# A change to a kernel

A Trainium2 kernel in raw Bass. Each change is traced through the code before it is run; then its result is given, and at the end why.

## The inputs

From the reference program:

~~~python
D_MODEL = 1024
BATCH = 1
SEQ = 256
DEPTH = 1
DEC_BATCH = 8
DEC_SEQ = 1
PAST_LEN = 2048
PAGE_SIZE = 128
D_MIX = D_MODEL
DA = D_MIX // 2
H_A = 8
BH = DA // H_A
DB = D_MIX - DA
H_B = 4
DV = DB // H_B
DK = DV // 2
GATE_RANK = 16
GATE_TAU = 16.0
GLA_CHUNK = 64
CONV_W = 4
C_RG = 8.0
IN_COLS = 2 * DA + 2 * H_B * DK + 2 * DB + GATE_RANK
N_EXPERTS = 32
TOP_K = 4
D_FF = D_MODEL
SWIGLU_ALPHA = 1.702
SWIGLU_LIMIT = 7.0
MOE_BLOCK = 128
N_META = 16
EPS = 1e-6
kernel_name = 'hymba_rglru_gla_moe_step'
_drawn_inputs = setup_inputs
def setup_inputs(seed: int = 0) -> dict:
    key = jax.random.key(seed)
    ks = iter(jax.random.split(key, 40))
    nrm = lambda shape, scale: scale * jax.random.normal(next(ks), shape, jnp.float32)
    a_base = jax.random.uniform(next(ks), (DEPTH, DA), jnp.float32, 0.9, 0.999) ** (1.0 / C_RG)
    lam = jnp.log(a_base) - jnp.log1p(-a_base)
    return {
        'x_prompt': nrm((BATCH, SEQ, D_MODEL), 1.0),
        'x_sample': nrm((DEC_BATCH, DEC_SEQ, D_MODEL), 1.0),
        'state_conv': nrm((DEPTH, DEC_BATCH, CONV_W - 1, DA), 1.0),
        'state_lru': nrm((DEPTH, DEC_BATCH, DA), 0.5),
        'state_gla': nrm((DEPTH, DEC_BATCH, H_B, DK, DV), 0.5),
        'meta': nrm((N_META, D_MODEL), 1.0),
        'g_mix': 1.0 + nrm((DEPTH, D_MODEL), 0.02),
        'w_in': nrm((DEPTH, D_MODEL, IN_COLS), D_MODEL ** -0.5),
        'conv_w': nrm((DEPTH, CONV_W, DA), CONV_W ** -0.5),
        'conv_b': nrm((DEPTH, DA), 0.02),
        'w_rg_a': nrm((DEPTH, H_A, BH, BH), BH ** -0.5),
        'b_rg_a': nrm((DEPTH, DA), 0.02),
        'w_rg_x': nrm((DEPTH, H_A, BH, BH), BH ** -0.5),
        'b_rg_x': nrm((DEPTH, DA), 0.02),
        'lam': lam,
        'gn_a': 1.0 + nrm((DEPTH, DA), 0.02),
        'w_gate_up': nrm((DEPTH, GATE_RANK, H_B * DK), GATE_RANK ** -0.5),
        'b_gate': nrm((DEPTH, H_B * DK), 0.1),
        'gn_b': 1.0 + nrm((DEPTH, DV), 0.02),
        'w_out': nrm((DEPTH, D_MIX, D_MODEL), D_MIX ** -0.5),
        'g_ffn': 1.0 + nrm((DEPTH, D_MODEL), 0.02),
        'w_router': nrm((DEPTH, D_MODEL, N_EXPERTS), D_MODEL ** -0.5),
        'b_router': nrm((DEPTH, N_EXPERTS), 0.01),
        'w_gu': nrm((DEPTH, N_EXPERTS, D_MODEL, 2 * D_FF), D_MODEL ** -0.5),
        'b_gu': nrm((DEPTH, N_EXPERTS, 2 * D_FF), 0.02),
        'w_down': nrm((DEPTH, N_EXPERTS, D_FF, D_MODEL), D_FF ** -0.5),
        'b_down': nrm((DEPTH, N_EXPERTS, D_MODEL), 0.02),
        'g_final': 1.0 + nrm((D_MODEL,), 0.02),
    }
def setup_inputs(seed=0):
    import zlib
    import numpy as np
    out = dict(_drawn_inputs(seed))
    spreads = {}
    factors = {'b_rg_a': 5.676, 'b_rg_x': 4.087, 'b_gu': 6.325, 'b_down': 7.29, 'g_final': 3.073}
    for name, (base, spread) in spreads.items():
        noise = np.random.default_rng([zlib.crc32(name.encode()), seed]).standard_normal(out[name].shape)
        drawn = base * np.exp(spread * noise) if base else spread * noise
        out[name] = __import__('jax').numpy.asarray(drawn.astype(out[name].dtype))
    for name, factor in factors.items():
        out[name] = (out[name] * factor).astype(out[name].dtype)
    return out
~~~

## The kernel

This version passes the check below. Parts that the changes do not touch are left out, as marked.

~~~python
import concourse.bass as bass
from concourse import mybir
from contextlib import ExitStack
def hybrid_layer_kernel(nc, A, O):
    fp32 = mybir.dt.float32
    f32r = mybir.dt.float32r
    i32 = mybir.dt.int32
    ALU = mybir.AluOpType
    ACT = mybir.ActivationFunctionType
    AX = mybir.AxisListType
    P = 128
    NM = A["meta"].shape[0]
    SEQ, D = A["x_prompt"].shape[1:]
    NB = A["x_sample"].shape[0]
    TP = NM + SEQ
    NT = TP + NB
    DA = A["state_lru"].shape[2]
    HB, DK, DV = A["state_gla"].shape[2:]
    GR = A["w_gate_up"].shape[1]
    NE, FF = A["w_gu"].shape[1], A["w_down"].shape[2]
    EPS = 1e-6
    CH = 64
    SB = 16
    NCH = SEQ // CH
    NSB = CH // SB
    KD = D // P
    MA = DA // P
    HP = HB // 2
    TC = 3
    TL = NT - 2 * P
    NF = 2 * FF // P
    C_RG, TAU, TOPK = 8.0, 16.0, 4
    ALPHA, LIMIT = 1.702, 7.0
    CLAMP = 40.0
    S = 64
    NV = NE * -(-NT // S)
    NPIECE = 12
    NATIVE = (2, 9)
    GU = list(range(8))
    DN = list(range(8, 12))
    split_gu = [p for p in GU if p not in NATIVE]
    split_dn = [p for p in DN if p not in NATIVE]
    ring_slot = {(p, q): 2 * (n % 2) + q for n, p in enumerate(split_gu + split_dn) for q in range(2)}
    assert len(split_gu + split_dn) % 2 == 0
    TURNS = len(split_gu) % 2 == 1
    def order(p, n, ahead=True, q=1):
        ng, nd = 2 * len(split_gu), 2 * len(split_dn)
        if p in GU:
            before = 0 if isinstance(n, int) and n == 0 else n * (ng + nd) - nd
            return before + 2 * split_gu.index(p) + q + 1
        return (n + 1) * (ng + nd) - nd + (ng if ahead else 0) + 2 * split_dn.index(p) + q + 1
    ctx = ExitStack()
    with ctx:
        sems = {}
        def sem(name):
            if name not in sems:
                sems[name] = ctx.enter_context(nc.semaphore(name))
            return sems[name]
        def sb(stack, name, shape, dt=fp32):
            return stack.enter_context(nc.sbuf_tensor(name, shape, dt))
        raw = sb(ctx, "raw", [P, NPIECE, 2048])
        yacc = sb(ctx, "yacc", [P, TC, D])
        ident = sb(ctx, "ident", [P, P])
        slot_no = sb(ctx, "slot_no", [P, 2 * S])
        ones = sb(ctx, "ones", [P, P])
# ... lines 66 to 71 left out
        G_MIX, CONV_W, CONV_B, BRA, BRX, LAM, GNA, BGATE, GNB = 0, 8, 24, 28, 32, 36, 40, 44, 46
# ... lines 73 to 91 left out
        xr = sb(me, "xr", [P, D])
        Gm = sb(me, "Gm", [P, TC, 2 * S])
        GT = sb(me, "GT", [P, TC * P])
        guS = sb(me, "guS", [S, 2048])
# ... lines 96 to 99 left out
        ps = ctx.enter_context(nc.psum_tensor("ps", [P, 8, 512], fp32))
        def flat(a):
            return a.rearrange("p a n -> p (a n)")
# ... lines 103 to 105 left out
        class Area:
            def __init__(self, ap):
                self.ap, self.at = ap, 0
            def cut(self, *dims):
                n = 1
                for d in dims:
                    n *= d
                got = self.ap[:, self.at:self.at + n]
                self.at += n
                assert self.at <= self.ap.shape[1]
                if len(dims) == 2:
                    got = got.rearrange("p (a b) -> p a b", a=dims[0])
                elif len(dims) == 3:
                    got = got.rearrange("p (a b c) -> p a b c", a=dims[0], b=dims[1])
                return got
# ... lines 121 to 130 left out
        PT = early.cut(NCH + 1, HB, CH)
        XW = TP + 3
# ... lines 133 to 142 left out
        VT = second.cut(NCH + 1, HB * DV)
        KT = second.cut(NCH + 1, HB * DK)
# ... lines 145 to 154 left out
        NO = 3 + NB + 1 + NB
        OT = kflat[:, 1120:1120 + MA * NO].rearrange("p (m n) -> p m n", m=MA)
        OS = kflat[0:NO, 1280:1280 + DA]
# ... lines 158 to 164 left out
        WA = flat(tt)[:, 0:MA * P].rearrange("p (m n) -> p m n", m=MA)
        WX = flat(tt)[:, MA * P:2 * MA * P].rearrange("p (m n) -> p m n", m=MA)
# ... lines 167 to 180 left out
        bdn = yS[0:NE, :]
        GTd = GT[0:NE, :]
        gfin = flat(raw[:, 0:1, :])[:, 0:D]
        yout = flat(raw[:, 1:3, :])[:, 0:TC * D].rearrange("p (c d) -> p c d", c=TC)
# ... lines 185 to 189 left out
        def projections():
            yield "in_lr", lambda k: wlr[:, k, :], GR
            for name, w in (("in_qk", wqk), ("in_v", wvv), ("in_xa", wv[:, 0]), ("in_ya", wv[:, 1]), ("in_g", wv[:, 2])):
                for m in range(4):
                    yield name, (lambda k, w=w, m=m: w[:, k, m * P:(m + 1) * P]), P
        TILES = list(projections())
        N_XA = 13
        VTILES = (5, 6, 7, 8)
        def evacuator(t):
            act = [n for n in range(len(TILES)) if n in VTILES or n >= N_XA]
            return ("proj_act", act.index(t) + 1) if t in act else ("proj_dve", t + 1 - sum(n < t for n in act))
        def e_of(i):
            return i if isinstance(i, int) else i % NE
        @block.sync
        def _(sp):
            def load(dst, src, name):
                sp.dma_start(dst, src).then_inc(sem(name), 16)
# ... lines 207 to 244 left out
            def piece(p, i, first=False):
                if not first:
                    if p in NATIVE:
                        sp.wait_ge(sem(f"native_used{p}"), i)
                    else:
                        sp.wait_ge(sem("hi_made"), order(p, i - 1))
                        sp.wait_ge(sem("lo_made"), order(p, i - 1))
                e = e_of(i)
                if p in GU:
                    src = A["w_gu"][0, bass.ds(e, 1), p * P:(p + 1) * P, :].rearrange("e p n -> (e p) n")
                    load(raw[:, p, :], src, f"piece_in{p}")
                else:
                    r = (p - 8) * 2 * P
                    src = A["w_down"][0, bass.ds(e, 1), r:r + 2 * P, :].rearrange("e (k p) n -> p (e k) n", p=P)
# ... lines 259 to 280 left out
            for p in DN:
                if p in NATIVE:
                    sp.wait_ge(sem(f"native_used{p}"), last - 1)
                else:
                    sp.wait_ge(sem("hi_made"), order(p, last - 2))
                    sp.wait_ge(sem("lo_made"), order(p, last - 2))
# ... lines 287 to 313 left out
        def lags(i, ahead, between):
            n = i if isinstance(i, int) else NE
            return ahead, between and n >= 1, n >= 2
        def ring_free(eng, p, n, ahead, q):
            turn = (p == split_gu[0] and isinstance(n, int) and n == 1) or (p == split_dn[0] and not ahead)
            at = order(p, n, ahead, q) - (2 if turn and TURNS else 4)
            if not isinstance(at, int) or at > 0:
                eng.wait_ge(sem("split_used"), at)
        @block.gpsimd
        def _(pool):
            pool.memset(ident[:, :], 0.0).then_inc(sem("zeroed"), 1)
            pool.memset(ones[:, :], 1.0).then_inc(sem("zeroed"), 1)
            pool.memset(cm[:, :], 1.0).then_inc(sem("zeroed"), 1)
            pool.memset(WA, 0.0).then_inc(sem("zeroed"), 1)
            pool.memset(WX, 0.0).then_inc(sem("zeroed"), 1)
            pool.wait_ge(sem("zeroed"), 5)
            pool.affine_select(out=ident[:, :], in_=ident[:, :], compare_op=ALU.not_equal, fill=1.0,
                               base=0, pattern=[[-1, P]], channel_multiplier=1).then_inc(sem("ident_ready"), 1)
            pool.affine_select(out=cm[:, :], in_=cm[:, :], compare_op=ALU.is_ge, fill=0.0,
# ... lines 333 to 348 left out
            def body(i, ahead=True, between=True):
                if between and lags(i, ahead, between)[1]:
                    pool.wait_ge(sem("gm_hot"), i)
                    pool.tensor_tensor(Gm[:, :, :], Gm[:, :, :], gate[:, :, bass.ds(i - 1, 1)].broadcast_to([P, TC, 2 * S]),
                                       ALU.mult).then_inc(sem("gm_ready"), 1)
            pool.wait_ge(sem("pos_ready"), 1)
            passes(pool, body)
        @block.scalar
        def _(act):
            chain = [0]
            def link(ins):
                chain[0] += 1
                ins.then_inc(sem("act_chain"), 1)
                act.wait_ge(sem("act_chain"), chain[0])
            def row(dst, src, name="par_in"):
                act.dma_start(dst, src).then_inc(sem(name), 16)
            def by_tile(ap):
                return ap.rearrange("a (r c) -> (a r) c", c=P)
# ... lines 367 to 388 left out
            for t in VTILES:
                act.wait_ge(sem("proj_done"), t + 1)
                act.activation(proj[:, t - 1, :], ps[:, t % 4, 0:NT], ACT.Copy).then_inc(sem("proj_act"), 1)
            act.wait_ge(sem("shifted"), 1)
            act.activation(eb, bc[:, :, NM - 1:TP:CH], ACT.Exp).then_inc(sem("decays"), 1)
# ... lines 394 to 400 left out
            for c, (t0, n) in enumerate(chunks):
                act.wait_ge(sem("turned"), c + 1)
                act.activation(VT[0:n, c, :], ps[0:n, 6, :], ACT.Copy).then_inc(sem("vt"), 1)
                act.activation(KT[0:n, c, :], ps[0:n, 7, 0:HB * DK], ACT.Copy).then_inc(sem("vt"), 1)
            for t in range(13, 17):
                act.wait_ge(sem("proj_done"), t + 1)
                act.activation(proj[:, t - 1, :], ps[:, t % 4, 0:NT], ACT.Gelu_apprx_tanh).then_inc(sem("proj_act"), 1)
            for m in range(MA):
                act.wait_ge(sem("rg_done"), 2 * m + 1)
                act.activation(rr[:, m, :], ps[:, 6, 0:NT], ACT.Sigmoid, bias=pv[:, BRA + m:BRA + m + 1]).then_inc(sem("rg_sig"), 1)
                act.wait_ge(sem("rg_done"), 2 * m + 2)
                act.activation(ii[:, m, :], ps[:, 7, 0:NT], ACT.Sigmoid, bias=pv[:, BRX + m:BRX + m + 1]).then_inc(sem("rg_sig"), 1)
            for t in range(17, 21):
                act.wait_ge(sem("proj_done"), t + 1)
                act.activation(proj[:, t - 1, :], ps[:, t % 4, 0:NT], ACT.Silu).then_inc(sem("proj_act"), 1)
            act.wait_ge(sem("log_a"), 1)
            act.activation(aa, rr, ACT.Exp).then_inc(sem("a_ready"), 1)
            act.activation(tt, rr, ACT.Tanh, scale=-1.0).then_inc(sem("a_ready"), 1)
            act.wait_ge(sem("om"), 1)
            act.activation(tt, tt, ACT.Sqrt, scale=2.0).then_inc(sem("om_root"), 1)
            act.wait_ge(sem("var_a"), 1)
            act.activation(aa[:, 0, :], aa[:, 0, :], ACT.Sqrt).then_inc(sem("std_a"), 1)
            act.wait_ge(sem("o_done"), 1)
            act.activation(tt, ps[:, 0:HB, 0:NT], ACT.Square).then_inc(sem("o_sq"), 1)
            act.wait_ge(sem("var_b"), 1)
            act.activation(T3, T3, ACT.Sqrt).then_inc(sem("std_b"), 1)
            for c in range(TC):
                act.wait_ge(sem("h_ready"), 2 * c + 2)
                if c == 0:
                    act.wait_ge(sem("out_mix"), 16 * (1 + NB + 5))
                act.activation(u2[:, c, :], yacc[:, c, :], ACT.Square, accum_out=ssq[:, c:c + 1]).then_inc(sem("ssq"), 1)
            act.wait_ge(sem("var"), 2)
            act.activation(rstd, ssq, ACT.Sqrt).then_inc(sem("std"), 1)
            for c in range(TC):
                act.wait_ge(sem("u2_ready"), c + 1)
                act.activation(uhi[:, c, :], u2[:, c, :], ACT.Copy).then_inc(sem("uhi_ready"), 1)
            for n in range(6):
                act.wait_ge(sem("u2_turned"), n + 1)
                act.activation(u2T[:, 4 * (n % 2):4 * (n % 2) + 4, (n // 2) * P:(n // 2 + 1) * P],
                               ps[:, n, :].rearrange("p (k t) -> p k t", k=4), ACT.Copy).then_inc(sem("u2T_ready"), 1)
            act.wait_ge(sem("lg_shift"), 1)
            act.activation(em, em, ACT.Exp).then_inc(sem("lg_exp"), 1)
            act.wait_ge(sem("gd_turned"), 1)
            act.activation(GTd, ps[0:NE, 0, 0:TC * P], ACT.Copy).then_inc(sem("gd_ready"), 1)
            def gathered_rows(n):
                act.wait_ge(sem("gathered"), n + 1)
                act.activation(yS[:, :].rearrange("p (a n) -> p a n", a=2), ps[:, 6:8, :], ACT.Copy).then_inc(sem("xr_ready"), 1)
            def turned_rows(n):
                act.wait_ge(sem("x_turned"), n + 1)
                if not isinstance(n, int) or n >= 1:
                    act.wait_ge(sem("split_used"), order(7, n - 1))
                act.activation(xT[:, :, :], ps[:, 6:8, :].rearrange("p a (k s) -> p (a k) s", k=4), ACT.Copy).then_inc(sem("xT_ready"), 1)
            act.wait_ge(sem("bd_done"), 6)
            gathered_rows(0)
            turned_rows(0)
            def body(i, ahead=True, between=True):
                do_i, do_j, do_m = lags(i, ahead, between)
                static = isinstance(i, int)
                def hi(p, n):
                    if p in NATIVE:
                        return
                    act.wait_ge(sem(f"piece_in{p}"), 16 * n + 16)
                    for q in range(2):
                        ring_free(act, p, n, ahead, q)
                        act.activation(ringhi[:, ring_slot[p, q], :], raw[:, p, q * 1024:(q + 1) * 1024], ACT.Copy).then_inc(sem("hi_made"), 1)
                def low_rows(n):
                    if n == 0:
                        act.wait_ge(sem("split_used"), order(7, i))
                        if not static or i >= 1:
                            act.wait_ge(sem("guS_ready"), 2 * i)
                    else:
                        act.wait_ge(sem("guS_ready"), 2 * i + 1)
                    act.activation(xr[0:S, :].rearrange("p (a n) -> p a n", a=2), ps[S:2 * S, 2 * n:2 * n + 2, :], ACT.Copy).then_inc(sem("low_ready"), 1)
                if do_i:
                    hi(0, i)
                if do_m:
                    act.wait_ge(sem("split_used"), order(11, i - 2, do_j))
                    if not static or i >= 3:
                        act.wait_ge(sem("scattered"), 6 * (i - 2))
                    if do_i:
                        act.wait_ge(sem("x_turned"), i + 1)
                    act.activation(yS[:, :].rearrange("p (a n) -> p a n", a=2), ps[:, 4:6, :], ACT.Copy).then_inc(sem("yS_ready"), 1)
                if do_i:
                    hi(1, i)
                if do_m:
                    act.wait_ge(sem("gt_turned"), i - 1)
                    act.activation(GT[:, :], ps[:, 6, 0:TC * P], ACT.Copy).then_inc(sem("gt_ready"), 1)
                if do_i:
                    hi(2, i)
                    hi(3, i)
                if do_j:
                    act.wait_ge(sem("clipped"), i)
                    act.activation(sig[:, :], hS[:, 0, :], ACT.Sigmoid, scale=ALPHA).then_inc(sem("sig_ready"), 1)
                if do_i:
                    hi(4, i)
                if do_j:
                    act.wait_ge(sem("acted"), i)
                    if not static or i >= 2:
                        act.wait_ge(sem("split_used"), order(11, i - 2))
                    act.activation(actT[:, :, 0:S], sig[:, :].rearrange("p (k s) -> p k s", k=KD), ACT.Copy).then_inc(sem("act_hi"), 1)
                if do_i:
                    for p in (5, 6, 7):
                        hi(p, i)
                if do_j:
                    hi(8, i - 1)
                if do_i:
                    gathered_rows(i + 1)
                    low_rows(0)
                if do_j:
                    hi(9, i - 1)
                    hi(10, i - 1)
                if do_i:
                    turned_rows(i + 1)
                    low_rows(1)
                if do_j:
                    hi(11, i - 1)
            last = passes(act, body)
            act.wait_ge(sem("added"), 6 * last + 6)
            for c in range(TC):
                act.activation(junk, yacc[:, c, :], ACT.Square, accum_out=ssq[:, c:c + 1]).then_inc(sem("ssq"), 1)
                act.wait_ge(sem("ssq"), 2 * TC + c + 1)
            act.wait_ge(sem("var"), 3)
            act.activation(rstd, ssq, ACT.Sqrt).then_inc(sem("std"), 1)
        @block.vector
        def _(dve):
            chain = [0]
            def link(*many):
                for ins in many:
                    chain[0] += 1
                    ins.then_inc(sem("dve_chain"), 1)
                dve.wait_ge(sem("dve_chain"), chain[0])
            dve.memset(yacc[:, 2, :], 0.0).then_inc(sem("tail_zero"), 1)
            link(dve.memset(seg[:, :], 1.0), dve.memset(xp[:, :, 0:3], 0.0))
            for t0, _ in chunks:
                dve.memset(seg[:, t0:t0 + 1], 0.0).then_inc(sem("seg_ready"), 1)
            dve.memset(seg[:, TP:NT], 0.0).then_inc(sem("seg_ready"), 1)
            dve.wait_ge(sem("par_turned"), 1)
            dve.tensor_copy(pv[:, :], ps[:, 0, 0:47]).then_inc(sem("par_ready"), 1)
            dve.tensor_copy(cs, ps[:, 1, 0:MA * 32].rearrange("p (m n) -> p m n", m=MA)).then_inc(sem("par_ready"), 1)
            dve.tensor_copy(bguT[:, :, :], ps[:, 2, :].rearrange("p (f e) -> p f e", f=NF)).then_inc(sem("par_ready"), 1)
            dve.wait_ge(sem("ssq"), TC)
            dve.tensor_scalar(ssq, ssq, 1.0 / D, EPS, ALU.mult, ALU.add).then_inc(sem("var"), 1)
            dve.wait_ge(sem("std"), 1)
            link(dve.reciprocal(rstd, rstd))
            for c in range(TC):
                dve.tensor_scalar(xn[:, c, :], yacc[:, c, :], rstd[:, c:c + 1], None, ALU.mult).then_inc(sem("xn_ready"), 1)
            dve.wait_ge(sem("par_ready"), 3)
            for k in range(KD):
                dve.wait_ge(sem("u_turned"), k + 1)
                dve.tensor_scalar(uT[:, k, :], ps[:, k, 0:NT], pv[:, G_MIX + k:G_MIX + k + 1], None, ALU.mult).then_inc(sem("uT_ready"), 1)
            lam = pv[:, LAM:LAM + MA]
            dve.scalar_tensor_tensor(out=la0, in0=lam, scalar=-1.0, in1=lam, op0=ALU.mult, op1=ALU.max).then_inc(sem("lam_abs"), 1)
            def take(t):
                dve.wait_ge(sem("proj_done"), t + 1)
                if t == 0:
                    dve.tensor_copy(lrT[:, :], ps[0:GR, 0, 0:NT]).then_inc(sem("proj_dve"), 1)
                else:
                    dve.tensor_copy(proj[:, t - 1, :], ps[:, t % 4, 0:NT]).then_inc(sem("proj_dve"), 1)
            for t in range(5):
                take(t)
            for a in range(HP):
                dve.wait_ge(sem("z_done"), a + 1)
                link(dve.tensor_scalar(la[:, a, :], ps[:, 4 + a, 0:NT], pv[:, BGATE + a:BGATE + a + 1], None, ALU.add))
            dve.scalar_tensor_tensor(out=bc, in0=la, scalar=-1.0, in1=la, op0=ALU.mult, op1=ALU.max).then_inc(sem("z_abs"), 1)
            link(dve.tensor_scalar(ta, la, 0.0, 1.0 / TAU, ALU.min, ALU.mult))
            dve.wait_ge(sem("z_log"), 1)
            link(dve.scalar_tensor_tensor(out=la, in0=bc, scalar=-1.0 / TAU, in1=ta, op0=ALU.mult, op1=ALU.add))
# ... lines 568 to 594 left out
            for mine, other, dst in ((up, low, qE[1]), (low, up, qE[0])):
                link(dve.scalar_tensor_tensor(out=dst[mine], in0=qk[0][mine], scalar=DK ** -0.5, in1=qE[0][mine], op0=ALU.mult, op1=ALU.mult),
                     dve.tensor_scalar(qS[0 if mine is low else 1][mine], qk[0][mine, :, TP:NT], DK ** -0.5, None, ALU.mult))
                dve.memset(dst[other], 0.0).then_inc(sem("qk_ready"), 1)
                dve.memset(qS[0 if mine is low else 1][other], 0.0).then_inc(sem("qk_ready"), 1)
            dve.scalar_tensor_tensor(out=qI[:, :, 0:TP], in0=qk[0][:, :, 0:TP], scalar=DK ** -0.5, in1=qI[:, :, 0:TP],
                                     op0=ALU.mult, op1=ALU.mult).then_inc(sem("qk_ready"), 1)
# ... lines 602 to 611 left out
            for j in range(4):
                for m in range(MA):
                    src = xp[:, m, j:j + TP]
                    past = csv[:, m, j, :] if j < 3 else xa[:, m, TP:NT]
                    if j == 0:
                        cb = pv[:, CONV_B + m:CONV_B + m + 1]
                        link(dve.tensor_scalar(xc[:, m, 0:TP], src, w(j, m), cb, ALU.mult, ALU.add),
                             dve.tensor_scalar(xc[:, m, TP:NT], past, w(j, m), cb, ALU.mult, ALU.add))
                    else:
                        one = dve.scalar_tensor_tensor(out=xc[:, m, 0:TP], in0=src, scalar=w(j, m), in1=xc[:, m, 0:TP], op0=ALU.mult, op1=ALU.add)
                        two = dve.scalar_tensor_tensor(out=xc[:, m, TP:NT], in0=past, scalar=w(j, m), in1=xc[:, m, TP:NT], op0=ALU.mult, op1=ALU.add)
                        if j < 3:
                            link(one, two)
                        else:
                            one.then_inc(sem("xc_ready"), 1)
                            two.then_inc(sem("xc_ready"), 1)
# ... lines 628 to 656 left out
            for c in range(NCH + 1):
# ... lines 658 to 661 left out
                if c == 0:
                    link(dve.tensor_copy(new, ps[:, 4, 0:HP * DV].rearrange("p (a v) -> p a v", a=HP)))
                else:
                    link(*[dve.scalar_tensor_tensor(out=new[:, a, :], in0=old[:, a, :], scalar=eb[:, a, c:c + 1],
                                                    in1=ps[:, 4 + c % 2, a * DV:(a + 1) * DV], op0=ALU.mult, op1=ALU.add) for a in range(HP)])
# ... lines 667 to 760 left out
            for u in range(6):
                c, n = divmod(u, 2)
                dve.wait_ge(sem("bd_done"), u + 1)
                dst = yacc[:, c, n * 512:(n + 1) * 512]
                dve.tensor_tensor(dst, ps[:, u, :], dst, ALU.add).then_inc(sem("added"), 1)
            def one_hot(n):
                if not isinstance(n, int) or n >= 1:
                    dve.wait_ge(sem("gathered"), n)
                dve.tensor_tensor(selz[:, :, S:2 * S], slot_no[:, 0:S].unsqueeze(1).broadcast_to([P, TC, S]),
                                  pos[:, :, bass.ds(n, 1)].broadcast_to([P, TC, S]), ALU.is_equal).then_inc(sem("sel_ready"), 1)
            one_hot(0)
            one_hot(1)
            def body(i, ahead=True, between=True):
                do_i, do_j, do_m = lags(i, ahead, between)
                def lo(p, n, halves=(0, 1)):
                    if p in NATIVE:
                        return
                    for q in halves:
                        dve.wait_ge(sem("hi_made"), order(p, n, ahead, q))
                        ring_free(dve, p, n, ahead, q)
                        dve.tensor_tensor(ringlo[:, ring_slot[p, q], :], raw[:, p, q * 1024:(q + 1) * 1024],
                                          ringhi[:, ring_slot[p, q], :].bitcast(fp32), ALU.subtract).then_inc(sem("lo_made"), 1)
                def collect(us):
                    for u in us:
                        c, n = divmod(u, 2)
                        dve.wait_ge(sem("scattered"), 6 * (i - 2) + u + 1)
                        if u == 0:
                            dve.wait_ge(sem("added"), 6 * (i - 2) + 6)
                        dst = yacc[:, c, n * 512:(n + 1) * 512]
                        dve.tensor_tensor(dst, ps[:, 6 + u % 2, :], dst, ALU.add).then_inc(sem("added"), 1)
                if do_i:
                    lo(0, i)
                if do_j:
                    dve.wait_ge(sem("gu_turned"), i)
                    for n in range(2):
                        dve.tensor_tensor(hS[:, n, :].rearrange("p (k s) -> p k s", k=8), ps[:, 6 + n, :].rearrange("p (k s) -> p k s", k=8),
                                          bguT[:, 8 * n:8 * n + 8, bass.ds(e_of(i - 1), 1)].broadcast_to([P, 8, S]), ALU.add).then_inc(sem("biased"), 1)
                if do_i:
                    lo(1, i)
                if do_j:
                    dve.wait_ge(sem("biased"), 2 * i)
                    dve.tensor_scalar(hS[:, 0, :], hS[:, 0, :], LIMIT, None, ALU.min).then_inc(sem("clipped"), 1)
                    dve.tensor_scalar(hS[:, 1, :], hS[:, 1, :], LIMIT, -LIMIT, ALU.min, ALU.max).then_inc(sem("lin_clipped"), 1)
                if do_i:
                    lo(2, i)
                    lo(3, i, (0,))
                if do_j:
                    if do_m:
                        dve.wait_ge(sem("gt_turned"), i - 1)
                    dve.tensor_tensor(Gm[:, :, :], slot_no[:, :].unsqueeze(1).broadcast_to([P, TC, 2 * S]),
                                      pos[:, :, bass.ds(i - 1, 1)].broadcast_to([P, TC, 2 * S]), ALU.is_equal).then_inc(sem("gm_hot"), 1)
                    dve.wait_ge(sem("lin_clipped"), i)
                    dve.scalar_tensor_tensor(out=hS[:, 1, :], in0=hS[:, 1, :], scalar=1.0, in1=hS[:, 0, :], op0=ALU.add, op1=ALU.mult).then_inc(sem("product"), 1)
                if do_i:
                    lo(3, i, (1,))
                if do_m:
                    collect((0, 1))
                if do_j:
                    dve.wait_ge(sem("product"), i)
                    dve.wait_ge(sem("sig_ready"), i)
                    dve.tensor_tensor(sig[:, :], hS[:, 1, :], sig[:, :], ALU.mult).then_inc(sem("acted"), 1)
                if do_i:
                    lo(4, i)
                if do_m:
                    collect((2, 3))
                if do_i:
                    lo(5, i)
                if do_m:
                    collect((4, 5))
                if do_j:
                    dve.wait_ge(sem("act_hi"), i)
                    dve.tensor_tensor(actT[:, :, S:2 * S], sig[:, :].rearrange("p (k s) -> p k s", k=KD),
                                      actT[:, :, 0:S].bitcast(fp32), ALU.subtract).then_inc(sem("act_lo"), 1)
                if do_i:
                    lo(6, i)
                    lo(7, i)
                if do_j:
                    lo(8, i - 1)
                if do_i:
                    one_hot(i + 2)
                for n in range(2):
                    if do_i:
                        dve.wait_ge(sem("low_ready"), 2 * i + n + 1)
                        if n == 0 and (not isinstance(i, int) or i >= 1):
                            dve.wait_ge(sem("gu_turned"), i)
                        dve.tensor_tensor(guS[:, n * 1024:(n + 1) * 1024].rearrange("p (a n) -> p a n", a=2), ps[0:S, 2 * n:2 * n + 2, :],
                                          xr[0:S, :].rearrange("p (a n) -> p a n", a=2), ALU.add).then_inc(sem("guS_ready"), 1)
                    if do_j:
                        if n == 0:
                            lo(9, i - 1)
# ... lines 851 to 861 left out
        def _(pe):
            pe.wait_ge(sem("ident_ready"), 1)
            pe.wait_ge(sem("par_in"), 16 * 12)
            pe.transpose(ps[:, 0, 0:47], pin[0:47, :], ident[0:47, 0:47])
            for m in range(MA):
                pe.transpose(ps[:, 1, 32 * m:32 * m + 32], cst[0:32, m * P:(m + 1) * P], ident[0:32, 0:32])
            for f in range(NF):
                last = pe.transpose(ps[:, 2, NE * f:NE * (f + 1)], bgr[0:NE, f * P:(f + 1) * P], ident[0:NE, 0:NE])
            last.then_inc(sem("par_turned"), 1)
            pe.wait_ge(sem("xn_ready"), TC)
            pe.wait_ge(sem("par_ready"), 3)
            for k in range(KD):
                for c in range(TC):
                    r = rows_of[c]
                    last = pe.transpose(ps[:, k, c * P:c * P + r], xn[0:r, c, k * P:(k + 1) * P], ident[0:r, 0:r])
                last.then_inc(sem("u_turned"), 1)
            pe.wait_ge(sem("uT_ready"), KD)
            def project(t):
                name, w, rows = TILES[t]
                pe.wait_ge(sem(name), 16)
                if t >= 4:
                    who, n = evacuator(t - 4)
                    pe.wait_ge(sem(who), n)
                for k in range(KD):
                    last = pe.matmul(ps[0:rows, t % 4, 0:NT], w(k), uT[:, k, :], start=(k == 0), stop=(k == KD - 1))
                last.then_inc(sem("proj_done"), 1)
# ... lines 888 to 897 left out
            for c, (t0, n) in enumerate(chunks):
                if c >= 1:
                    pe.wait_ge(sem("vt"), 2 * c)
                for h in range(HB):
                    pe.transpose(ps[0:n, 6, h * DV:(h + 1) * DV], proj[:, 4 + h, t0:t0 + n], ident[:, :])
                for a in range(HP):
                    last = pe.transpose(ps[0:n, 7, a * P:(a + 1) * P], kD[:, a, t0:t0 + n], ident[:, :])
                last.then_inc(sem("turned"), 1)
            for t in range(13, 17):
# ... lines 907 to 909 left out
            for c, (t0, n) in enumerate(chunks):
                if c >= 2:
                    pe.wait_ge(sem("masked"), 2 * (c - 1))
                for h in range(HB):
                    a, r = h // 2, slice(64 * (h % 2), 64 * (h % 2) + 64)
                    for i in range(max(1, n // SB)):
                        keys = kIl[r, a, :] if c == 0 else kI[r, a, i, (c - 1) * CH:c * CH]
                        col = a * CH + SB * i
                        last = pe.matmul(ps[0:n, 4 + 2 * (c % 2) + h % 2, col:col + SB], keys,
# ... lines 919 to 949 left out
            for h in range(HB):
                last = pe.transpose(ps[0:NB, 4, h * DV:(h + 1) * DV], proj[:, 4 + h, TP:NT], ident[:, :])
            last.then_inc(sem("vs_turned"), 1)
            pe.wait_ge(sem("vs_ready"), 1)
            pe.wait_ge(sem("rg_sig"), 2 * MA)
            vh = vs[0:NB, :].rearrange("p (a h v) -> p a h v", a=HP, h=2)
            for b in range(NB):
                for half in range(2):
                    last = pe.matmul(ps[64 * half:64 * half + 64, 4 + b // 2, (b % 2) * 256:(b % 2) * 256 + 256],
                                     ident[0:NB, b:b + 1].broadcast_to([NB, 64]), vh[:, :, half, :], start=True, stop=True)
            last.then_inc(sem("v_spread"), 1)
            pe.wait_ge(sem("sample_state"), 1)
# ... lines 962 to 967 left out
            for m in range(MA):
                last = pe.transpose(ps[0:NO, 5, m * P:(m + 1) * P], OT[:, m, :], ident[:, :])
            last.then_inc(sem("rows_turned"), 1)
            pe.wait_ge(sem("a_sq"), 1)
# ... lines 972 to 987 left out
                last.then_inc(sem("out_done"), 1)
            for c in range(TC):
                pe.wait_ge(sem("u2_ready"), c + 1)
                for q in range(2):
                    for k in range(4):
                        last = pe.transpose(ps[:, 2 * c + q, k * P:(k + 1) * P], u2[:, c, (4 * q + k) * P:(4 * q + k + 1) * P], ident[:, :])
                    last.then_inc(sem("u2_turned"), 1)
            pe.wait_ge(sem("u2T_ready"), 6)
            for c in range(TC):
                for k in range(KD):
                    pe.matmul(ps[:, 6, c * NE:(c + 1) * NE], u2T[:, k, c * P:(c + 1) * P], wr[:, k, :], start=(k == 0), stop=False)
                last = pe.matmul(ps[:, 6, c * NE:(c + 1) * NE], ones[0:1, :], brow[0:1, :], start=False, stop=True)
            last.then_inc(sem("lg_done"), 1)
            pe.wait_ge(sem("mask_ready"), 1)
            for c in range(TC):
                pe.matmul(ps[:, 7, c * NE:(c + 1) * NE], tri, mk[:, c, :], start=True, stop=(c == 0))
                for b in range(c):
                    pe.matmul(ps[:, 7, c * NE:(c + 1) * NE], ones[:, :], mk[:, b, :], start=False, stop=(b == c - 1))
            for c in range(TC):
                last = pe.matmul(ps[:, 7, TC * NE:(TC + 1) * NE], ones[:, :], mk[:, c, :], start=(c == 0), stop=(c == TC - 1))
            last.then_inc(sem("rank_done"), 1)
            pe.wait_ge(sem("gates_ready"), 1)
            for c in range(TC):
                last = pe.transpose(ps[0:NE, 0, c * P:(c + 1) * P], em[:, c, :], ident[:, :])
            last.then_inc(sem("gd_turned"), 1)
            pe.wait_ge(sem("gd_ready"), 1)
            for u in range(6):
                c, n = divmod(u, 2)
                pe.matmul(ps[:, u, :], GTd[:, c * P:(c + 1) * P], bdn[:, n * 512:(n + 1) * 512], start=True, stop=True).then_inc(sem("bd_done"), 1)
            pe.wait_ge(sem("ulo_ready"), TC)
            pe.wait_ge(sem("selz_edges"), 2)
            def gather(n):
                pe.wait_ge(sem("sel_ready"), n + 1)
                for w in range(2):
                    cols = slice(w * 512, (w + 1) * 512)
                    for c in range(TC):
                        pe.matmul(ps[:, 6 + w, :], selz[:, c, S:3 * S], uhi[:, c, cols], start=(c == 0), stop=False)
                        last = pe.matmul(ps[:, 6 + w, :], selz[:, c, 0:2 * S], ulo[:, c, cols], start=False, stop=(c == TC - 1))
                last.then_inc(sem("gathered"), 1)
            def turn_rows(n):
                pe.wait_ge(sem("xr_ready"), n + 1)
                for k in range(KD):
                    last = pe.transpose(ps[:, 6 + k // 4, (k % 4) * P:(k % 4 + 1) * P], yS[:, k * P:(k + 1) * P], ident[:, :])
                last.then_inc(sem("x_turned"), 1)
            pe.wait_ge(sem("pos_ready"), 1)
            gather(0)
            turn_rows(0)
            def body(i, ahead=True, between=True):
                do_i, do_j, do_m = lags(i, ahead, between)
                def products(p, n, pairs):
                    for q in range(2):
                        if p in NATIVE:
                            if q == 0:
                                pe.wait_ge(sem(f"piece_in{p}"), 16 * n + 16)
                        else:
                            pe.wait_ge(sem("lo_made"), order(p, n, ahead, q))
                        for dst, x2, col, first, final in pairs[q]:
                            cols = slice(col, col + 512)
                            if p in NATIVE:
                                last = pe.matmul(dst, x2.bitcast(fp32), raw[:, p, q * 1024 + col:q * 1024 + col + 512], start=first, stop=final)
                            else:
                                pe.matmul(dst, x2, ringhi[:, ring_slot[p, q], cols], start=first, stop=False)
                                last = pe.matmul(dst, x2, ringlo[:, ring_slot[p, q], cols], start=False, stop=final)
                        if p not in NATIVE:
                            last.then_inc(sem("split_used"), 1)
                        elif q == 1:
                            last.then_inc(sem(f"native_used{p}"), 1)
                def gu(p):
                    products(p, i, [[(ps[:, n, :], xT[:, p, :], (n % 2) * 512, p == 0, p == 7) for n in (2 * q, 2 * q + 1)] for q in range(2)])
                def dn(p):
                    products(p, i - 1, [[(ps[:, 4 + n, :], actT[:, 2 * (p - 8) + q, :], n * 512, p == 8 and q == 0, p == 11 and q == 1)
                                         for n in range(2)] for q in range(2)])
                def scatter(us):
                    for u in us:
                        c, n = divmod(u, 2)
                        if u >= 2:
                            pe.wait_ge(sem("added"), 6 * (i - 1) + u - 1)
                        else:
                            pe.wait_ge(sem("gt_ready"), i - 1)
                            pe.wait_ge(sem("yS_ready"), i - 1)
                        pe.matmul(ps[:, 6 + n, :], GT[:, c * P:(c + 1) * P], yS[:, n * 512:(n + 1) * 512], start=True, stop=True).then_inc(sem("scattered"), 1)
                if do_i or do_j:
                    pe.wait_ge(sem("xT_ready"), i + 1)
                if do_j:
                    pe.wait_ge(sem("guS_ready"), 2 * i)
                    for f in range(NF):
                        last = pe.transpose(ps[:, 6 + f // 8, (f % 8) * S:(f % 8 + 1) * S], guS[:, f * P:(f + 1) * P], ident[0:S, 0:S])
                    last.then_inc(sem("gu_turned"), 1)
                if do_i:
                    if not do_j:
                        pe.wait_ge(sem("added"), 6)
                    gu(0)
                    gu(1)
                if do_m:
                    pe.wait_ge(sem("gm_ready"), i - 1)
                    if do_j:
                        pe.wait_ge(sem("biased"), 2 * i)
                    else:
                        pe.wait_ge(sem("added"), 6 * (i - 1))
                    for c in range(TC):
                        last = pe.transpose(ps[:, 6, c * P:(c + 1) * P], Gm[:, c, :], ident[:, :])
                    last.then_inc(sem("gt_turned"), 1)
                if do_i:
                    gu(2)
                if do_m:
                    scatter((0, 1))
                if do_i:
                    gu(3)
                if do_m:
                    scatter((2, 3))
                if do_i:
                    gu(4)
                if do_m:
                    scatter((4, 5))
                if do_i:
                    gu(5)
                    gu(6)
                    if do_m:
                        pe.wait_ge(sem("added"), 6 * i)
                    elif do_j:
                        pe.wait_ge(sem("biased"), 2 * i)
                    gather(i + 1)
                    gu(7)
                if do_j:
                    pe.wait_ge(sem("act_lo"), i)
                    if do_m:
                        pe.wait_ge(sem("yS_ready"), i - 1)
                    dn(8)
                if do_i:
                    turn_rows(i + 1)
                if do_j:
                    for p in (9, 10, 11):
                        dn(p)
            passes(pe, body)
_INS = ["x_prompt", "x_sample", "state_conv", "state_lru", "state_gla", "meta", "g_mix", "w_in", "conv_w", "conv_b",
        "w_rg_a", "b_rg_a", "w_rg_x", "b_rg_x", "lam", "gn_a", "w_gate_up", "b_gate", "gn_b", "w_out", "g_ffn",
        "w_router", "b_router", "w_gu", "b_gu", "w_down", "b_down", "g_final"]
_OUTS = [("y_p", (1, 256, 1024)), ("y_s", (8, 1, 1024)), ("conv_p", (1, 1, 3, 512)), ("lru_p", (1, 1, 512)),
         ("gla_p", (1, 1, 4, 64, 128)), ("conv_s", (1, 8, 3, 512)), ("lru_s", (1, 8, 512)), ("gla_s", (1, 8, 4, 64, 128))]
def kernel(**inputs):
    import numpy as np
    import concourse.bacc as bacc
    from concourse.bass_utils import run_bass_kernel_spmd
    nc = bacc.Bacc("TRN2", target_bir_lowering=False, num_devices=1)
    arrays, ins, outs = {}, {}, {}
    for name in _INS:
        a = np.ascontiguousarray(inputs[name])
        arrays[f"in_{name}"] = a
        ins[name] = nc.dram_tensor(f"in_{name}", a.shape, mybir.dt.from_np(a.dtype), kind="ExternalInput").ap()
    for name, shape in _OUTS:
        outs[name] = nc.dram_tensor(f"out_{name}", shape, mybir.dt.float32, kind="ExternalOutput").ap()
    hybrid_layer_kernel(nc, ins, outs)
    r = run_bass_kernel_spmd(nc, [arrays], core_ids=[0])
    return tuple(r.results[0][f"out_{name}"] for name, _ in _OUTS)
~~~

## The check

Each version is built for the chip and then run in the instruction-level simulator with its race detector on. The run must end, and the outputs must be finite and agree with the reference within bounds. A version can fail by a data race, a semaphore race, a deadlock, NaN or inf, wrong values, a read of memory that it has not written, or a refusal by the build. The simulator fills memory that was never written with NaN and refuses most reads of bytes that still belong to an earlier tile. The race detector takes semaphore waits and drains, with what follows from them, as order. Queue order serves between TensorE's matmuls and transposes, except in the row-tile case below; on another engine it does not order a compute instruction's write after an earlier compute instruction's read, whatever the distance. It also counts as data races, when nothing orders them, two engines on one PSUM bank and 32-partition quadrant, reads included; two matmuls from different row tiles of one tiling mode into one bank and quadrant; and two Pool instructions in which different Q7 cores both read or both write the same 16 partitions, the cores being counted from each operand's start partition. A wait on an engine's compute instruction covers its earlier compute instructions. Most reads of SBUF or PSUM bytes last written under another tensor's name are refused, padding included.

## Change 1, to the kernel above

~~~diff
--- before.py
+++ after.py
@@ -484,7 +484,7 @@
                     hi(1, i)
                 if do_m:
                     act.wait_ge(sem("gt_turned"), i - 1)
-                    act.activation(GT[:, :], ps[:, 6, 0:TC * P], ACT.Copy).then_inc(sem("gt_ready"), 1)
+                    act.activation(GT[:, :], ps[:, 6 if do_i else 0, 0:TC * P], ACT.Copy).then_inc(sem("gt_ready"), 1)
                 if do_i:
                     hi(2, i)
                     hi(3, i)
@@ -1066,27 +1066,30 @@
                             pe.wait_ge(sem("gt_ready"), i - 1)
                             pe.wait_ge(sem("yS_ready"), i - 1)
                         pe.matmul(ps[:, 6 + n, :], GT[:, c * P:(c + 1) * P], yS[:, n * 512:(n + 1) * 512], start=True, stop=True).then_inc(sem("scattered"), 1)
-                if do_i or do_j:
+                def turn_gates():
+                    pe.wait_ge(sem("gm_ready"), i - 1)
+                    pe.wait_ge(sem("biased"), 2 * (i if do_i else i - 1))
+                    for c in range(TC):
+                        last = pe.transpose(ps[:, 6 if do_i else 0, c * P:(c + 1) * P], Gm[:, c, :], ident[:, :])
+                    last.then_inc(sem("gt_turned"), 1)
+                if do_i:
                     pe.wait_ge(sem("xT_ready"), i + 1)
-                if do_j:
+                    if do_j:
+                        pe.wait_ge(sem("guS_ready"), 2 * i)
+                    else:
+                        pe.wait_ge(sem("added"), 6)
+                    gu(0)
+                elif do_j:
                     pe.wait_ge(sem("guS_ready"), 2 * i)
+                    turn_gates()
+                if do_j:
                     for f in range(NF):
                         last = pe.transpose(ps[:, 6 + f // 8, (f % 8) * S:(f % 8 + 1) * S], guS[:, f * P:(f + 1) * P], ident[0:S, 0:S])
                     last.then_inc(sem("gu_turned"), 1)
                 if do_i:
-                    if not do_j:
-                        pe.wait_ge(sem("added"), 6)
-                    gu(0)
                     gu(1)
-                if do_m:
-                    pe.wait_ge(sem("gm_ready"), i - 1)
-                    if do_j:
-                        pe.wait_ge(sem("biased"), 2 * i)
-                    else:
-                        pe.wait_ge(sem("added"), 6 * (i - 1))
-                    for c in range(TC):
-                        last = pe.transpose(ps[:, 6, c * P:(c + 1) * P], Gm[:, c, :], ident[:, :])
-                    last.then_inc(sem("gt_turned"), 1)
+                if do_m and (do_i or not do_j):
+                    turn_gates()
                 if do_i:
                     gu(2)
                 if do_m:
~~~

### Trace

1. Hunks in diff order.
   - Scalar GT copy: source is bank 6 when `do_i`, otherwise bank 0; semaphores `gt_turned` and `gt_ready` keep their counts.
   - Tensor queue, new `turn_gates`: waits `gm_ready` at i-1 and `biased` at 2i with `do_i`, else 2(i-1); Gm is transposed into bank 6 or bank 0.
   - The `xT_ready` wait is kept under `do_i` only.
   - `gu(0)` moves ahead of the guS transposes (banks 6 and 7).
   - With `do_j` and no `do_i`, `turn_gates` runs before the guS transposes.
   - The old gate block is removed. With it go `biased` 2i in the pass that has `do_j` but no `do_i`, and `added` 6(i-1) in the final pass.

2. Which passes exist? `passes` is left out. `dn(p)` works on `i - 1`, and the scatter in body i lags by two. The end of the scalar queue waits `added` at 6*last+6. The router-bias adds give 6, and each body from 2 on adds 6, so body i leaves 6i. The final body is therefore last+1, the final `dn` belongs to body last, and `gu` last ran in body last-1. With L = last, body L has `do_j` and `do_m` without `do_i`, and body L+1 has `do_m` only. The diff's `elif do_j` names the same pass.

3. Body 0: `xT_ready` 1, `added` 6, `gu(0)`, no transposes, `gu(1)`. The wait `added` 6 still stands before banks 0 to 3 are overwritten, so the trip is as before.

4. Body 1, with `do_i` and `do_j`: does `gu(0)` now overwrite banks 0 to 3 too early? Their readers are `low_rows` (partitions 64 to 127) and the vector adds into guS (partitions 0 to 63). `pe.wait_ge(sem("guS_ready"), 2 * i)` waits 2, reached after the second add, which itself waited for `low_ready` 2. Both readers are done.

5. Can moving `gu(0)` ahead of `gu_turned` deadlock? `gu(0)` needs `lo_made` for piece 0. The vector queue issues `lo(0, i)` before `dve.wait_ge(sem("gu_turned"), i)`. `lo(0, i)` needs `hi(0, i)`, the first item of the scalar body. Their `ring_free` waits name `split_used` of pieces consumed in the preceding body. No cycle passes through `gu_turned`.

6. A middle trip, i = 5: `xT_ready` 6, `guS_ready` 10, `gu(0)`, transposes into banks 6 and 7, `gu_turned` 5, `gu(1)`. Then `turn_gates` waits `gm_ready` 4 and `biased` 10 and writes bank 6. `biased` 10 means that the vector reads of banks 6 and 7 have ended. Next is `gu(2)`, then scatter. The scalar copy reads bank 6 after `gt_turned` 4, and scatter waits `gt_ready` 4. This trip is ordered.

7. Body L: is the dropped `xT_ready` L+1 missed before the guS transposes write banks 6 and 7? The scalar queue reads those banks in `turned_rows(L)`, inside body L-1, followed by `low_rows(1)`, whose `low_ready` 2L the vector queue awaited before `guS_ready` 2L. A wait on an engine's compute instruction covers its earlier compute instructions, so the tensor queue's wait on `guS_ready` 2L includes that read.

8. Body L, bank 0: its earlier readers end by `guS_ready` 2L, as in step 4. `gm_ready` L-1 comes from body L-1's Pool multiply. Gm is not overwritten until the vector queue has `gt_turned` L-1, raised by the moved `turn_gates`. The scalar copy reads bank 0, the bank just written, and nothing else in body L touches bank 0.

9. Body L, banks 6 and 7 after the transposes. The tensor order is now `guS_ready` 2L, `gm_ready` L-1, `biased` 2(L-1), Gm into bank 0, guS into banks 6 and 7, `gu_turned` L, then `scatter((0, 1))`. The vector queue answers `gu_turned` L by reading `ps[:, 6 + n, :]` in two adds, raising `biased` to 2L-1 and 2L. Scatter's first matmul writes `ps[:, 6, :]` with `start=True`. What holds it behind those reads? For u < 2 the lines are `pe.wait_ge(sem("gt_ready"), i - 1)` and `pe.wait_ge(sem("yS_ready"), i - 1)`.

10. Does `gt_ready` L-1 imply `biased` 2L? The scalar copy behind it waits only for `gt_turned` L-1, raised by `turn_gates` before the transposes. Earlier on the scalar queue in body L stands the yS copy, which waits `split_used` for piece 11 of the previous round and `scattered` 6(L-2), both from body L-1 or before. `hi` is skipped. The first scalar wait touching body L's vector work is `clipped` L, after the GT copy. So neither semaphore implies `biased` 2L.

11. Could the matmul's own queue help? Tensor order puts scatter behind the transposes, but says nothing of the vector reads. The old block waited `biased` 2i here before writing bank 6; the new one waits 2(L-1), already met. The read of `ps[:, 6, :]` and then `ps[:, 7, :]` is thus unordered with scatter's writes of banks 6 and 7 on all 128 partitions. The Trainium skill's PSUM page says that a TensorE write and a VectorE access to one bank and quadrant at once raise a collision, with colliding reads mostly returning wrong data. The addresses overlap too: scatter overwrites the very values the adds need.

12. Body L+1: was `added` 6L needed? `turn_gates` writes bank 0; its previous reader is the scalar copy, covered by `gt_ready` L-1 before body L's scatter. Scatter then writes banks 6 and 7, last read by `collect((4, 5))` in body L. That collect precedes `act_lo` L on the vector queue, and the tensor queue waited for `act_lo` L before `dn(8)`. This removal is covered. `biased` 2L is reachable, so it does not hang.

13. Weighing: the operands remain legal, no new unwritten read appears, and no cycle was found. The fault met first is in body L: scatter into banks 6 and 7 against the bias adds, with no path of waits between them. Wrong values could follow from it, but the missing order is present on every schedule, so the forecast is that the race detector reports a data race in PSUM.

Verdict before the run: it fails with a data race (chance of passing: 4 in 100).

### Result

The version failed with a data race.

~~~text
PsumBankConflict: PSUM bank conflict (core 0): DVE READ(ps) and the earlier PE WRITE(ps) both use PSUM bank 6, partitions 0-31, and nothing orders them: the earlier instruction is PE instruction #4792 and engine DVE is only synchronized with PE instructions through #4791.
Prior Instruction I-3681 :  PE Matmult wait:S[yS_ready]>=R[PE_tmp_3654] out=[dt.float32@ps_set+3072:[[4096, 128], [1, 512]]] in=[dt.float32@yS_set:[[1024, 128], [1, 512]], dt.float32@GT_set:[[384, 128], [1, 128]]] start_tensor_calc=True stop_tensor_calc=True tile_size=(128, 128) tile_position=(0, 0)  update:S[scattered]++1
Current Instruction I-2090 : DVE TensorTensor wait:S[gu_turned]>=R[DVE_tmp_2087] out=[dt.float32@hS_set:[[1024, 128], [1, 512]]] in=[dt.float32@ps_set+3072:[[4096, 128], [1, 512]], dt.float32@bguT_set+31:[[512, 128], [32, 8], [0, 64]]] op=AluOpType.add  update:S[biased]++1
~~~

## Trying a fix

Step 9 names it, with 10 and 11: I-3681 is the `yS_ready` scatter writing bank 6 (`ps_set+3072` = 6*512), and I-2090 is body L's first bias add after `gu_turned`. A wait for `biased` 2L after the transposes restores order and keeps the early gate turn.

~~~diff
--- before.py
+++ after.py
@@ -1091,4 +1091,6 @@
                 if do_m and (do_i or not do_j):
                     turn_gates()
+                elif do_m:
+                    pe.wait_ge(sem("biased"), 2 * i)
                 if do_i:
                     gu(2)
~~~

In body L the first scatter now follows both bias adds, so banks 6 and 7 are free. The adds need only `gu_turned` L, already raised, so no cycle forms; `biased` reaches 2L exactly. Other bodies keep their waits, and body L+1 already awaits `biased` 2L. Bank 0 and the dropped `xT_ready` and `added` waits recount as covered. The left-out lines, `passes` above all, are the remaining risk, and a small one. Chance of passing: 93 in 100.

The patched version passed the check.

The run confirms that the added wait passes the check; the patched version was not run on a chip. It cures the fault: in body L both bias adds end before scatter writes banks 6 and 7, so bank 7 is covered by the same line. All of the change stays, the early gate turn included. Scatter in that body gives up its overlap with the adds. The printed lines show no other place to mend.

## Why change 1 failed

The deciding rule is the checker's: two engines may not use one PSUM bank and 32-partition quadrant unless something orders them. The PSUM page of the Trainium skill names this a hardware error too.

Before the change, the gate block stood after the guS transposes, and its wait for `biased` 2i protected scatter as well. A chip is exposed to harm (not run): the collision corrupts reads, and a scatter that lands first destroys the values awaiting the bias.

The trace in hindsight. The forecast was right, and for the real cause; steps 9 to 11 decided it.

One side statement is false. Step 2, "The router-bias adds give 6": the six come from the `bd_done` adds of the `GTd` and `bdn` products, while the router bias `brow` enters in the logits matmul. The count of 6 holds.

Step 2 inferred the sequence of bodies, `passes` being left out; the read at `bguT_set+31`, the last of 32 experts, agrees with a final round. Bank 7 is not named in the message, though u = 1 lacked the same wait. Step 12's claim that dropping `added` is covered is supported by the patched version, which leaves that wait out and passed.

To carry over. When a block that contains a semaphore wait is moved ahead of another PSUM write, check in each loop variant which later instruction into the same banks had relied on that wait, and whether its remaining waits imply the readers have finished.
